# A change to a kernel

A Trainium2 kernel in Tile. Each change is traced through the code before it is run; then its result is given, and at the end why.

## The inputs

From the reference program:

~~~python
D_MODEL = 1024
BATCH = 1
SEQ = 512
DEPTH = 2
F32 = jnp.float32
N_MIXERS = 4
N_META = 16
EXPAND = 2
D_INNER = EXPAND * D_MODEL
RMS_EPS = 1e-6
LN_EPS = 1e-5
ROPE_THETA = 10000.0
Q_BLOCK = 128
HY_SHORT = 3
HY_EMB = 33
HY_BANDS = (HY_EMB - 1) // 2
HY_HIDDEN = 64
HY_SHORT_DECAY_PCT = 0.3
HY_LONG_DECAY_PCT = 1.5
HY_DECAY_TARGET = 1e-2
HY_FILTER_EPS = 1e-6
DA_HEAD_DIM = 64
DA_V_DIM = 2 * DA_HEAD_DIM
DA_HEADS = D_INNER // DA_V_DIM
DA_QK = DA_HEADS * 2 * DA_HEAD_DIM
DA_NORM_EPS = 1e-5
GDN_HEAD_DIM = 128
GDN_V_HEADS = D_INNER // GDN_HEAD_DIM
GDN_K_HEADS = GDN_V_HEADS // 2
GDN_QK = GDN_K_HEADS * GDN_HEAD_DIM
GDN_SHORT = 3
GDN_CHUNK = 64
CF_WIDTH = 31
N_A = (DEPTH + 3) // N_MIXERS
N_B = (DEPTH + 2) // N_MIXERS
N_C = (DEPTH + 1) // N_MIXERS
N_D = DEPTH // N_MIXERS
kernel_name = "hybrid_bidir_interleaved_encoder"
~~~

The reference program's inputs, by name, type and shape:

~~~text
x: float32 [1, 512, 1024]
meta: float32 [16, 1024]
norm_pre: float32 [2, 1024]
norm_post: float32 [2, 1024]
hy_w_in: float32 [1, 1024, 8192]
hy_b_in: float32 [1, 8192]
hy_conv_w: float32 [1, 3, 6144]
hy_conv_b: float32 [1, 6144]
hy_f_w1: float32 [1, 33, 64]
hy_f_b1: float32 [1, 64]
hy_f_w2: float32 [1, 64, 64]
hy_f_b2: float32 [1, 64]
hy_f_w3: float32 [1, 64, 64]
hy_f_b3: float32 [1, 64]
hy_f_w4: float32 [1, 64, 4096]
hy_f_freq: float32 [1, 64]
hy_skip: float32 [1, 2048]
hy_w_out: float32 [1, 2048, 1024]
da_w_in: float32 [1, 1024, 8192]
da_lambda: float32 [1, 4, 64]
da_subln: float32 [1, 128]
da_w_out: float32 [1, 2048, 1024]
gdn_w_in: float32 [0, 1024, 6208]
gdn_conv_w: float32 [0, 3, 4096]
gdn_a_log: float32 [0, 2, 16]
gdn_dt_bias: float32 [0, 2, 16]
gdn_o_norm: float32 [0, 128]
gdn_w_out: float32 [0, 2048, 1024]
cf_w_in: float32 [0, 1024, 6144]
cf_b_in: float32 [0, 6144]
cf_dw_w: float32 [0, 31, 2048]
cf_dw_b: float32 [0, 2048]
cf_ln_g: float32 [0, 2048]
cf_ln_b: float32 [0, 2048]
cf_w_out: float32 [0, 2048, 1024]
cf_b_out: float32 [0, 1024]
~~~

## The kernel

This version passes the check below. Parts that the changes do not touch are left out, as marked.

~~~python
import math
from contextlib import ExitStack
import numpy as np
import concourse.bass as bass
import concourse.tile as tile
from concourse import mybir
from concourse.masks import make_identity
F32 = mybir.dt.float32
F32R = mybir.dt.float32r
I32 = mybir.dt.int32
AF = mybir.ActivationFunctionType
ALU = mybir.AluOpType
AX = mybir.AxisListType
PSUM = bass.MemoryType.PSUM
DRAM = bass.MemoryType.DRAM
P = 128
T = 528
TH = 264
META = 16
S = 512
D = 1024
E = 2048
KT = 8
NCH = 8
HEADS = 16
KB = 106
KTS = (106, 106, 106, 106, 104)
LAM_INIT = 0.8 - 0.6 * math.exp(-0.3 * 1)
NFFT = 1024
def shape_constants():
# ... lines 31 to 34 left out
    st = np.arange(16, dtype=f) / f(15)
# ... lines 36 to 49 left out
    def rot(tt):
        x = (np.asarray(tt) + 0.5)[:, None] * om
        s = np.where(np.asarray(tt) % 2 == 0, 1.0, -1.0)[:, None]
        return np.cos(x) + np.sin(x), (np.cos(x) - np.sin(x)) * s
    ev, od = np.arange(0, 256, 2), np.arange(1, 256, 2)
    neg = np.r_[np.arange(-16, 0, 2), np.arange(-15, 0, 2)]
    r = [rot(ev), rot(od)]
    vbas = np.stack([[r[q][k] for q in (0, 1)] for k in (0, 1)]).transpose(2, 0, 1, 3)
    rn = np.concatenate(rot(neg), axis=1)
# ... lines 59 to 66 left out
    rope = np.stack([np.tile(np.cos(ang), (4, 1)), np.tile(np.concatenate([-np.sin(ang), np.sin(ang)]), (2, 1))],
                    axis=1)
    c = dict(feat=feat, decay=decay, dtail=dtail, hbas=hbas, vbas=vbas, nbas=nbas, ibas=ibas, rope=rope)
    return {k: np.ascontiguousarray(v, dtype=f) for k, v in c.items()}
def lay_out(inp):
    a = {k: np.asarray(v) for k, v in inp.items()}
# ... lines 73 to 78 left out
    def mtiles(w, order):
        w4 = w.reshape(KT, P, -1, P).transpose(2, 1, 0, 3)
        return w4[order]
    order = []
    for c in range(NCH):
# ... lines 84 to 102 left out
    heads = lambda w: w.reshape(KT, P, HEADS, P).transpose(2, 1, 0, 3)
    d["w_k"] = heads(wi[:, E:2 * E])
    d["w_q"] = heads(wi[:, :E])
    d["w_z"] = heads(wi[:, 3 * E:])
# ... lines 107 to 110 left out
    d["w_out1"] = a["da_w_out"][0].reshape(16, P, D)
    return {k: np.ascontiguousarray(v) for k, v in d.items()}
def view(t, off, *dims, parts=None):
    pd = list(t.ap[0])
    if parts is not None:
        pd = [pd[0], parts]
    return bass.AP(tensor=t.tensor, offset=t.offset + off, ap=[pd] + [list(x) for x in dims])
class Filler:
    def __init__(self, trunk, items):
        self.trunk, self.items, self.at, self.step = trunk, items, 0, 0
        self.tiles, self.credit = {}, 0.0
    def fetch(self, i):
        if i < len(self.items) and i not in self.tiles:
            self.tiles[i] = [self.trunk.wtile(src) for src in self.items[i][0]]
    def one(self):
        i = self.at
        srcs, steps = self.items[i]
        if self.step == 0:
            self.fetch(i)
        cost, body = steps[self.step]
        body(self.tiles[i])
        self.step += 1
        if self.step == 1:
# ... lines 134 to 138 left out
    def run(self, us, until=None):
        self.credit += us
        end = len(self.items) if until is None else until
        while self.credit > 0 and self.at < end:
            self.one()
    def upto(self, end):
        while self.at < end:
            self.one()
        self.credit = min(self.credit, 0.0)
class Trunk:
    def __init__(self, ctx, tc, I, out, dbg=None):
        self.ctx, self.tc, self.nc, self.I, self.out, self.dbg = ctx, tc, tc.nc, I, out, dbg
        self.n = 0
    def name(self, s):
        self.n += 1
        return f"{s}_{self.n}"
    def tl(self, pool, shape, dt, tag, **kw):
        return pool.tile(shape, dt, tag=tag, name=self.name(tag), **kw)
    def load(self, dst, src):
        self.nc.sync.dma_start(dst, src)
    def copy_parts(self, dst, src):
        self.nc.sync.dma_start(dst.bitcast(F32), src.bitcast(F32))
    def hi(self, dst, src):
        self.nc.scalar.copy(dst, src)
    def lo(self, dst, src, hi, eng=None):
        (eng or self.nc.vector).tensor_tensor(dst, src, hi.bitcast(F32), op=ALU.subtract)
    def rsqrt(self, dst, src, scale, eps, n, rows=P):
        v, p = self.nc.vector, self.small
        a = self.tl(p, [P, 8], F32, "rs_a")[:rows, :n]
        y = self.tl(p, [P, 8], F32, "rs_y")[:rows, :n]
        q = self.tl(p, [P, 8], F32, "rs_q")[:rows, :n]
        v.tensor_scalar(a, src, scale, eps, op0=ALU.mult, op1=ALU.add)
        v.tensor_scalar(y.bitcast(I32), a.bitcast(I32), 1, None, op0=ALU.logical_shift_right)
        v.tensor_scalar(y.bitcast(I32), y.bitcast(I32), -1, 0x5F3759DF, op0=ALU.mult, op1=ALU.add)
        v.tensor_scalar(a, a, -0.5, None, op0=ALU.mult)
        for i in range(3):
            v.tensor_tensor(q, y, y, op=ALU.mult)
            v.tensor_tensor(q, q, a, op=ALU.mult)
            v.scalar_tensor_tensor(dst if i == 2 else y, q, 1.5, y, op0=ALU.add, op1=ALU.mult)
    def square(self, pool, part, src, k):
        if k < 2:
            part[k] = self.tl(pool, [P, TH], F32, "sqa", bufs=4)
            self.nc.scalar.activation(part[k], src, AF.Square)
        else:
            sq = self.tl(pool, [P, T], F32, "E", bufs=3)[:, :TH]
            self.nc.scalar.activation(sq, src, AF.Square)
            (self.nc.gpsimd if k % 2 else self.nc.vector).tensor_tensor(part[k % 2], part[k % 2], sq, op=ALU.add)
    def ss_close(self, part):
        nc = self.nc
        ps = self.tl(self.psB, [P, 512], F32, "b")
        for j in range(0, TH, P):
            m = min(P, TH - j)
            for i in (0, 1):
                nc.tensor.matmul(ps[:m, j // P:j // P + 1], part[i][:, j:j + m], self.ones[:, 0:1],
                                 start=i == 0, stop=i == 1)
        ss = self.tl(self.small, [P, 8], F32, "ss")
        nc.vector.memset(ss, 1.0)
        nc.vector.tensor_copy(ss[:, 0:2], ps[:, 0:2])
        nc.vector.tensor_copy(ss[:TH - 2 * P, 2:3], ps[:TH - 2 * P, 2:3])
        r = self.tl(self.small, [P, 8], F32, "rms")
        self.rsqrt(r[:, 0:3], ss[:, 0:3], 1.0 / D, 1e-6, 3)
        rb = self.tl(self.psB, [P, 512], F32, "b")
        for j in range(0, TH, P):
            m = min(P, TH - j)
            dg = self.tl(self.small, [P, P], F32, "diag", bufs=4)
            nc.vector.tensor_scalar(dg[:m, :m], self.ident[:m, :m], r[:m, j // P:j // P + 1], None, op0=ALU.mult)
            nc.tensor.matmul(rb[:, j:j + m], self.ones[:m, :], dg[:m, :m], start=True, stop=True)
        return rb
    def run(self):
        ctx, tc, nc, I = self.ctx, self.tc, self.nc, self.I
        pool = lambda name, **kw: ctx.enter_context(tc.tile_pool(name=name, **kw))
        self.psA = pool("psA", bufs=2, space=PSUM)
        self.psB = pool("psB", bufs=4, space=PSUM)
        self.cst = pool("cst", bufs=1)
        self.small = pool("small", bufs=2)
        self.wp = pool("wp", bufs=3)
# ... lines 215 to 231 left out
    def wtile(self, src, eng=None):
        raw = self.tl(self.wp, [P, 1024], F32, "wr", bufs=2)
        self.load(raw, src)
        h = self.tl(self.wp, [P, 1024], F32R, "wh")
        l = self.tl(self.wp, [P, 1024], F32R, "wl")
        self.hi(h, raw)
        self.lo(l, raw, h, eng)
        return h, l
    def project(self, ps, wt, first, part):
        te = self.nc.tensor
        wh, wl = wt
        for k in range(4 * part, 4 * part + 4):
            wk = slice(k * P, (k + 1) * P)
            for q, (w, x) in enumerate(((wh, self.xh), (wh, self.xl), (wl, self.xh))):
                st, sp = (k == 0 and q == 0), (k == KT - 1 and q == 2)
                if first:
                    te.matmul(ps, w[:, wk], x[:, k, first:T], start=st, stop=sp)
                else:
                    for h in (0, 1):
                        te.matmul(ps[:, h, :TH], w[:, wk], x[:, k, h * TH:(h + 1) * TH], start=st, stop=sp)
    def project_half(self, out, wt, h):
        wh, wl = wt
        for k in range(KT):
            wk = slice(k * P, (k + 1) * P)
            for q, (w, x) in enumerate(((wh, self.xh), (wh, self.xl), (wl, self.xh))):
                self.nc.tensor.matmul(out, w[:, wk], x[:, k, h * TH:(h + 1) * TH],
                                      start=(k == 0 and q == 0), stop=(k == KT - 1 and q == 2))
    def hyena(self):
        tc, nc, I = self.tc, self.nc, self.I
        v, g, s, te = nc.vector, nc.gpsimd, nc.scalar, nc.tensor
        with ExitStack() as cx:
            pool = lambda name, **kw: cx.enter_context(tc.tile_pool(name=name, **kw))
# ... lines 264 to 291 left out
            with ExitStack() as fx:
                fpool = lambda name: fx.enter_context(tc.tile_pool(name=name, bufs=1))
# ... lines 294 to 297 left out
                with tc.tile_pool(name="pf", bufs=1) as pf:
# ... lines 299 to 323 left out
    def first_load(self, pf):
        rows = []
        for j in range(5):
            n = P if j < 4 else T - 4 * P
            t = self.tl(pf, [P, D], F32, "row", bufs=3)
            self.load(t[:n], self.I["h0"][j * P:j * P + n])
            rows.append(t[:n])
        xt = self.tl(pf, [P, KT, T], F32, "xt")
        for k in range(KT):
            self.load(xt[:, k], self.I["xT"][:, k])
        return rows, xt
    def first_norm(self, pf, pa, loaded):
        nc = self.nc
# ... lines 337 to 344 left out
        for h in (0, 1):
            rb = self.tl(self.psB, [P, 512], F32, "b")
            for j in range(5):
                n = P if j < 4 else T - 4 * P
                a, b = max(j * P, h * TH), min(j * P + n, (h + 1) * TH)
                if a < b:
# ... lines 351 to 355 left out
        for k in range(KT):
            xn = self.tl(pa, [P, T], F32, "cv", bufs=4)
            for h in (0, 1):
                sl = slice(h * TH, (h + 1) * TH)
                nc.vector.scalar_tensor_tensor(xn[:, sl], xt[:, k, sl], self.gains[:, 0, k:k + 1], rbs[h][:, :TH],
                                               op0=ALU.mult, op1=ALU.mult)
            self.hi(self.xh[:, k], xn)
            self.lo(self.xl[:, k], xn, self.xh[:, k])
    def in_items(self, pa, b_in, cw, cb2, c, kinds, res):
        return [([self.I["w_in0"][8 * c + idx]],
                 [(2.75, lambda w, idx=idx, part=part: self.in_tile(pa, b_in, cw, cb2, c, idx, w[0], res, part))
                  for part in (0, 1)]) for idx in kinds]
    def in_tile(self, pa, b_in, cw, cb2, c, idx, wt, res, part):
        nc = self.nc
        v, g, s, te = nc.vector, nc.gpsimd, nc.scalar, nc.tensor
        wh, wl = wt
        i, kind = (idx // 2, "vx"[idx % 2]) if idx < 4 else ((idx - 4) // 2, "yz"[idx % 2])
        mt = {"v": 32, "x": 16, "y": 0, "z": 48}[kind] + 2 * c + i
        if part == 0:
            res["ps"] = self.tl(self.psA, [P, 2, 512], F32, "a")
        ps = res["ps"]
        self.project(ps, wt, 0, part)
        if part == 0:
            return
        pv = ps[:, :, :TH]
        r2 = lambda t: t.rearrange("p (h t) -> p h t", h=2)
        if kind == "z":
# ... lines 383 to 386 left out
            res["G", i] = gt
            return
        u = self.tl(pa, [P, T + 2], F32, "u", bufs=2)
        g.memset(u[:, 0:1], 0.0)
        g.memset(u[:, T + 1:T + 2], 0.0)
        s.activation(r2(u[:, 1:T + 1]), pv, AF.Identity, bias=b_in[:, mt:mt + 1])
        y = self.tl(pa, [P, T], F32, "cv", bufs=4)
        s.activation(r2(y), pv, AF.Identity, bias=cb2[:, mt:mt + 1], scale=cw[:, 1, mt:mt + 1])
        v.scalar_tensor_tensor(y, u[:, 0:T], cw[:, 0, mt:mt + 1], y, op0=ALU.mult, op1=ALU.add)
        v.scalar_tensor_tensor(y, u[:, 2:T + 2], cw[:, 2, mt:mt + 1], y, op0=ALU.mult, op1=ALU.add)
# ... lines 397 to 402 left out
    def sine_layer(self, pool, ps, dst, fb, col, rows):
        v, s = self.nc.vector, self.nc.scalar
        shp = lambda t: t[:rows].rearrange("p (h t) -> p h t", h=2)
        a = self.tl(pool, [P, T], F32, "sa", bufs=1)
        k = self.tl(pool, [P, T], F32, "sk", bufs=1)
        v.tensor_scalar(shp(a), ps[:rows, :, :TH], fb[:rows, col:col + 1], fb[:rows, 0:1], op0=ALU.add, op1=ALU.mult)
        magic = 12582912.0
        v.tensor_scalar(k[:rows], a[:rows], 1.0 / (2 * math.pi), magic, op0=ALU.mult, op1=ALU.add)
# ... lines 411 to 418 left out
    def tables(self, pf, vb, nb, ib, hb):
        g, I = self.nc.gpsimd, self.I
        fl = lambda t: t.rearrange("p a b c -> p (a b c)")
        for a in (0, 1):
# ... lines 423 to 441 left out
    def net_load(self, pf):
        t = {}
        for n, shape in (("feat", [33, T]), ("f_w1", [33, 64]), ("f_w2", [64, 64]), ("f_w3", [64, P]), ("f_fb", [P, 4])):
            t[n] = self.tl(pf, shape, F32, n)
            self.load(t[n], self.I[n])
        return t
    def filter_net(self, pf, hs, t):
        cur = t["feat"]
        for li, (w, rows) in enumerate((("f_w1", 64), ("f_w2", 64), ("f_w3", P))):
            ps = self.tl(self.psA, [P, 2, 512], F32, "a")
            for h in (0, 1):
                self.nc.tensor.matmul(ps[:rows, h, :TH], t[w], cur[:, h * TH:(h + 1) * TH], start=True, stop=True)
            nxt = self.tl(pf, [rows, T], F32, "hd", bufs=2)
            self.sine_layer(pf, ps, nxt, t["f_fb"], li + 1, rows)
            cur = nxt
        self.hi(hs, cur)
        self.lo(hs[64:], cur[64:], hs[64:])
    def filters(self, ph, hs, hb, dtl, rnt, dpf, dpb, hsp, run):
        nc = self.nc
        v, g, s = nc.vector, nc.gpsimd, nc.scalar
        odd = self.tl(self.acc, [P, 2, 2, 4, 256], F32R, "acc")
        even = self.tl(ph, [P, 2, 2, 4, 256], F32R, "pm2")
# ... lines 464 to 496 left out
    def taps(self, ph, c, hs, part):
        nc, I = self.nc, self.I
        v, g, s, te = nc.vector, nc.gpsimd, nc.scalar, nc.tensor
        pmh, pml = part
        w4 = self.tl(ph, [P, 2, 256], F32, "w4")
# ... lines 502 to 512 left out
        for q in range(4):
            dec = self.tl(ph, [P, 256], F32, "dec", bufs=3)
            self.load(dec, I["decay"][c][:, q])
            ps = self.tl(self.psB, [P, 512], F32, "b")
            s0 = 256 * (q % 2) + q // 2
            lhs = hs[:, s0:s0 + 255:2]
# ... lines 519 to 525 left out
            if q == 0:
                v.tensor_tensor(ab, pa[:, 0], pa[:, 1], op=ALU.max)
                v.tensor_tensor(pm[0:1, 0], pm[0:1, 0], pm[0:1, 1], op=ALU.add)
                v.tensor_scalar(pm[0:1, 0], pm[0:1, 0], 0.5, None, op0=ALU.mult)
            else:
                v.tensor_tensor(pa[:, 0], pa[:, 0], pa[:, 1], op=ALU.max)
                g.tensor_tensor(ab, ab, pa[:, 0], op=ALU.add)
            self.hi(pmh[:, :, q], pm)
            self.lo(pml[:, :, q], pm, pmh[:, :, q], g if q % 2 else v)
        return w4h, w4l, ab
    def tap_sums(self, c, got, hs, dtl, tail, nrm):
        te = self.nc.tensor
        w4h, w4l, ab = got
        pst = self.tl(self.psB, [P, 512], F32, "b")
        for pm in (0, 1):
            for i in (0, 1):
# ... lines 542 to 549 left out
    def tap_transform(self, ph, jt, hb, part, dst):
        nc = self.nc
        v, s = nc.vector, nc.scalar
        ho = self.tl(ph, [P, 4, 256], F32, "ho", bufs=2)
        ps = self.tl(self.psA, [P, 2, 512], F32, "a")
        for a in (0, 1):
            for par in (0, 1):
# ... lines 557 to 568 left out
    def long_conv(self, pb, c, st, vb, nb, ib, rnt, dpf, dpb, hsp, skip, vn, run, need):
        nc, I = self.nc, self.I
        v, g, s, te = nc.vector, nc.gpsimd, nc.scalar, nc.tensor
        hf = []
        for jt in (0, 1):
            h = self.tl(pb, [P, 2, 2, 256], F32, "H", bufs=2)
            self.load(h.rearrange("p a b c -> p (a b) c"), hsp[:, jt])
            hf.append(h)
        pse = self.tl(self.psB, [P, 512], F32, "b")
        pso = self.tl(self.psB, [P, 512], F32, "b")
        psn = self.tl(self.psB, [P, 512], F32, "b")
        for i in (0, 1):
            v1 = st["v1", i]
# ... lines 582 to 592 left out
            for pm in (0, 1):
                o = slice(pm * 256 + i * P, pm * 256 + (i + 1) * P)
                te.transpose(pse[:, o], f[:, pm, 0:128], self.ident)
                te.transpose(pso[:, o], f[:, pm, 128:256], self.ident)
                te.transpose(psn[:16, o], f[:, pm, 256:272], self.ident)
        vh, vl = [], []
        for ps in (pse, pso):
# ... lines 600 to 610 left out
        for jt in (0, 1):
            xs = []
            for r in (0, 1):
                ps = self.tl(self.psB, [P, 512], F32, "b")
                n = 0
                for q in (0, 1):
# ... lines 617 to 636 left out
            for q, t in ((0, t1), (1, t4)):
                self.hi(h[:, q], t)
                self.lo(l[:, q], t, h[:, q])
            zh.append(h)
            zl.append(l)
        run(14.0)
        gs = []
        for i in (0, 1):
            ct = 2 * c + i
            pq = []
            for q in (0, 1):
                ps = self.tl(self.psB, [P, 512], F32, "b")
                n = 0
                for r in (0, 1):
                    for jt in (0, 1):
                        a = slice(i * P, (i + 1) * P)
                        for (zz, bb) in ((zh, ib[0]), (zh, ib[1]), (zl, ib[0])):
                            te.matmul(ps[:, :272], zz[jt][:, r, q, a], bb[:, r, jt], start=(n == 0), stop=(n == 11))
                            n += 1
                pq.append(ps)
            v1 = st["v1", i]
            psb = self.tl(pb, [P, 272], F32, "Ps", bufs=1)
            rn, mrn = rnt[:, 0, ct:ct + 1], rnt[:, 1, ct:ct + 1]
            s.activation(psb, pq[0][:, :272], AF.Copy, scale=rn)
            y = self.tl(pb, [P, T], F32, "y", bufs=2)
            v.scalar_tensor_tensor(y[:, 0:T:2], pq[1][:, 0:264], rn, psb[:, 0:264], op0=ALU.mult, op1=ALU.add)
            v.scalar_tensor_tensor(y[:, 511:0:-2], pq[1][:, 0:256], mrn, psb[:, 0:256], op0=ALU.mult, op1=ALU.add)
            v.scalar_tensor_tensor(y[:, 513:T:2], pq[1][:, 264:272], mrn, psb[:, 264:272], op0=ALU.mult, op1=ALU.add)
            for dp, o0, sg, vo, yo in ((dpf, 15, (1, -1), 16, 512), (dpb, 15, (-1, 1), 16 + 512, 0)):
                pr = self.tl(pb, [P, 16, 16], F32, "cr", bufs=1)
                g.tensor_tensor(pr, view(dp, ct * 31 + o0, [sg[0], 16], [sg[1], 16]),
                                view(v1, vo, [0, 16], [1, 16]), op=ALU.mult)
                rd = self.tl(pb, [P, 16], F32, "rd", bufs=2)
                v.tensor_reduce(rd, pr, axis=AX.X, op=ALU.add)
                v.tensor_tensor(y[:, yo:yo + 16], y[:, yo:yo + 16], rd, op=ALU.add)
            v.scalar_tensor_tensor(y, v1[:, 16:], skip[:, ct:ct + 1], y, op0=ALU.mult, op1=ALU.add)
            if i == 0:
                need()
            g.tensor_tensor(y, y, st["G", i], op=ALU.mult)
            gh = self.tl(pb, [P, T], F32R, "gh", bufs=2)
            gl = self.tl(pb, [P, T], F32R, "gl", bufs=2)
            self.hi(gh, y)
            self.lo(gl, y, gh)
            gs.append((gh, gl))
        st["g"] = gs
        run(1000.0)
    def out_items(self, c, st):
        step = lambda w, dt: self.out_tile(c, st, w, dt)
        last = c == NCH - 1
        if last:
            steps = [(0.7, lambda w, dt=dt, h=h: self.out_half(c, st, w, dt, h)) for h in (0, 1) for dt in range(KT)]
        else:
            steps = [(1.4, lambda w, dt=dt: step(w, dt)) for dt in range(KT)]
        return [([self.I["w_out0"][2 * c + i] for i in (0, 1)], steps)]
    def out_half(self, c, st, ws, dt, h):
        nc = self.nc
        gs = st["g"]
        ps = self.tl(self.psB, [P, 512], F32, "b")
        sl = slice(h * TH, (h + 1) * TH)
        for i in (0, 1):
            for q, (a, b) in enumerate(((0, 0), (0, 1), (1, 0))):
                nc.tensor.matmul(ps[:, :TH], ws[i][a][:, dt * P:(dt + 1) * P], gs[i][b][:, sl],
                                 start=(i == 0 and q == 0), stop=(i == 1 and q == 2))
        ya = self.yacc[:, dt, sl]
        nc.vector.tensor_tensor(ya, ya, ps[:, :TH], op=ALU.add)
    def out_tile(self, c, st, ws, dt):
        nc = self.nc
        gs = st["g"]
        ps = self.tl(self.psA, [P, 2, 512], F32, "a")
        for i in (0, 1):
            for q, (a, b) in enumerate(((0, 0), (0, 1), (1, 0))):
                for h in (0, 1):
                    nc.tensor.matmul(ps[:, h, :TH], ws[i][a][:, dt * P:(dt + 1) * P],
                                     gs[i][b][:, h * TH:(h + 1) * TH],
                                     start=(i == 0 and q == 0), stop=(i == 1 and q == 2))
        ya = self.yacc[:, dt].rearrange("p (h t) -> p h t", h=2)
        if c == 0:
            nc.scalar.copy(ya, ps[:, :, :TH])
        else:
            nc.vector.tensor_tensor(ya, ya, ps[:, :, :TH], op=ALU.add)
    def boundary(self, pc, steps):
        nc, I = self.nc, self.I
        v, g, s = nc.vector, nc.gpsimd, nc.scalar
        sls = [slice(h * TH, (h + 1) * TH) for h in (0, 1)]
        xts = []
        for k in range(KT):
            xt = self.tl(pc, [P, T], F32, "pp", bufs=8)
            self.load(xt, I["xT"][:, k])
            xts.append(xt)
        rb = [None, None]
        for h, sl in enumerate(sls):
            part = [None, None]
            for k in range(KT):
                self.square(pc, part, self.yacc[:, k, sl], k)
            rb[h] = self.ss_close(part)
        for h, sl in enumerate(sls):
            part = [None, None]
            for k in range(KT):
                ya = self.yacc[:, k, sl]
                v.scalar_tensor_tensor(ya, ya, self.gains[:, 1, k:k + 1], rb[h][:, :TH], op0=ALU.mult, op1=ALU.mult)
                (v if k % 2 else g).tensor_tensor(ya, ya, xts[k][:, sl], op=ALU.add)
                self.square(pc, part, ya, k)
            rb[h] = self.ss_close(part)
        for h, sl in enumerate(sls):
            for k in range(KT):
                xn = self.tl(pc, [P, T], F32, "ev", bufs=2)[:, :TH]
                v.scalar_tensor_tensor(xn, self.yacc[:, k, sl], self.gains[:, 2, k:k + 1], rb[h][:, :TH],
                                       op0=ALU.mult, op1=ALU.mult)
                self.hi(self.xh[:, k, sl], xn)
                self.lo(self.xl[:, k, sl], xn, self.xh[:, k, sl])
            for step in steps:
                step(h)
    def turn_back(self, pc, tt, hh):
        pt = self.tl(self.psB, [P, 512], F32, "b")
        for k in range(4):
            self.nc.tensor.transpose(pt[:, k * P:(k + 1) * P],
                                     self.yacc[:, 4 * hh + k, META + tt * P:META + (tt + 1) * P], self.ident)
        ho = self.tl(pc, [P, S], F32, "th", bufs=1)
        self.nc.scalar.copy(ho, pt)
        self.load(self.h1d[tt, :, hh * 512:(hh + 1) * 512], ho)
    def attention(self):
        tc, nc, I = self.tc, self.nc, self.I
        v, g, s, te = nc.vector, nc.gpsimd, nc.scalar, nc.tensor
        r2 = lambda t: t.rearrange("p (h t) -> p h t", h=2)
        with ExitStack() as cx:
            pool = lambda name, **kw: cx.enter_context(tc.tile_pool(name=name, **kw))
            k1 = pool("k1", bufs=1)
            pc = pool("pc", bufs=2)
            rope = self.tl(k1, [P, 2, T], F32, "rope")
            self.load(rope, I["rope"])
            gp = self.tl(k1, [P, D], F32, "gp")
            self.load(gp, view(I["gpost"], 0, [1, D]).with_ap([[0, P], [1, D]]) if False else
                      bass.AP(tensor=I["gpost"].tensor, offset=0, ap=[[0, P], [1, D]]))
            sub = self.tl(k1, [P, 1], F32, "sub")
            self.load(sub, I["subln"])
            v.tensor_scalar(sub, sub, 0.5 * (1.0 - LAM_INIT), None, op0=ALU.mult)
            lv = self.tl(k1, [1, 4, 64], F32, "lv")
            self.load(lv, I["lam"])
            lp = self.tl(k1, [1, 2, 64], F32, "lp")
            v.tensor_tensor(lp, lv[:, 0::2], lv[:, 1::2], op=ALU.mult)
            l2 = self.tl(k1, [1, 4], F32, "l2")
            v.tensor_reduce(l2[:, 0:2], lp, axis=AX.X, op=ALU.add)
            s.activation(l2[:, 0:2], l2[:, 0:2], AF.Exp)
            v.tensor_tensor(l2[:, 2:3], l2[:, 1:2], l2[:, 0:1], op=ALU.subtract)
            v.tensor_scalar(l2[:, 2:3], l2[:, 2:3], LAM_INIT, None, op0=ALU.subtract)
            ps = self.tl(self.psB, [P, 512], F32, "b")
            te.matmul(ps[:, 0:1], self.ones[0:1, :], l2[:, 2:3], start=True, stop=True)
            nlam = self.tl(k1, [P, 1], F32, "nlam")
            v.tensor_copy(nlam, ps[:, 0:1])
            pairs = [{} for _ in range(HEADS // 2)]
            hs = [{"pair": pairs[h // 2], "h": h} for h in range(HEADS)]
            items, first = [], {}
            kq = lambda h: self.k_items(pc, hs[h], rope) + self.q_items(pc, hs[h], rope)
            for h in range(HEADS + 1):
                first[h] = len(items)
                if h + 1 < HEADS:
                    items += kq(h + 1)
                if 0 < h < HEADS:
                    items += self.z_items(pc, hs[h])
                if h % 2 == 0 and h < HEADS:
                    items += self.v_items(pc, h // 2, pairs[h // 2])
                if h == 0:
                    items.append(([], [(0.5, lambda w, tt=tt, hh=hh: self.turn_back(pc, tt, hh))
                                       for tt in range(4) for hh in (0, 1)]))
                if h % 2 == 1 and 3 <= h < HEADS - 1:
                    items += self.o_items((h - 3) // 2, pairs[(h - 3) // 2])
                if h == HEADS:
                    items += self.o_items(6, pairs[6])
            first[HEADS + 1] = len(items)
            items += self.o_items(7, pairs[7], lambda tt: self.finish(tt, gp, h1s[tt]))
            fill = Filler(self, items)
            self.boundary(pc, self.first_head(pc, hs[0], rope))
            for h in range(HEADS + 1):
                if h == 1:
                    self.yo = self.tl(self.acc, [P, 4, D], F32, "acc")
                fill.upto(first[h])
                self.attend(pc, hs[h] if h < HEADS else None, hs[h - 1] if h else None,
                            hs[h - 2] if h > 1 else None, sub, nlam, lambda us, h=h: fill.run(us, first[h + 1]))
            self.gate_out(pc, hs[HEADS - 1])
            h1s = []
            for tt in range(4):
                h1 = self.tl(pc, [P, D], F32, ("ks", "qs")[tt % 2], bufs=2)
                self.load(h1, self.h1d[tt])
                h1s.append(h1)
            fill.upto(len(items))
    def finish(self, tt, gp, h1):
        v, g, s = self.nc.vector, self.nc.gpsimd, self.nc.scalar
        y = self.yo[:, tt]
        sq = self.tl(self.wp, [P, D], F32, "wr", bufs=2)
        ss = self.tl(self.small, [P, 8], F32, "ss1")
        s.activation(sq, y, AF.Square, accum_out=ss[:, 0:1])
        r = self.tl(self.small, [P, 8], F32, "rms")
        self.rsqrt(r[:, 0:1], ss[:, 0:1], 1.0 / D, 1e-6, 1)
        for hh in (0, 1):
            sl = slice(hh * 512, (hh + 1) * 512)
            v.scalar_tensor_tensor(y[:, sl], y[:, sl], r[:, 0:1], gp[:, sl], op0=ALU.mult, op1=ALU.mult)
            (g if hh == 0 else v).tensor_tensor(y[:, sl], y[:, sl], h1[:, sl], op=ALU.add)
            self.load(self.out[tt * P:(tt + 1) * P, sl], y[:, sl])
    def first_head(self, pc, st, rope):
        wk, wq, wz = [self.wtile(self.I[n][0]) for n in ("w_k", "w_q", "w_z")]
        pk, pq = [self.tl(self.psA, [P, 2, 512], F32, "a") for _ in (0, 1)]
        def keys(h):
            self.project_half(pk[:, h, :TH], wk, h)
            if h == 1:
                self.k_split(pc, st, self.rotate(pc, pk[:, :, :TH], rope, 0, T, 1.0))
        def queries(h):
            self.project_half(pq[:, h, :TH], wq, h)
            if h == 1:
                self.q_split(pc, st, self.rotate(pc, pq[:, :, :TH], rope, 0, T, 0.125)[:, META:])
        def gates(h):
            ps = self.tl(self.psB, [P, 512], F32, "b")
            self.project_half(ps[:, :TH], wz, h)
            if h == 0:
                st["z"] = self.tl(pc, [P, S], F32, "zg", bufs=2)
            a, b = (META, TH) if h == 0 else (0, TH)
            o = h * (TH - META)
            self.z_gate(pc, ps[:, a:b], st["z"][:, o:o + b - a])
        return [keys, queries, gates]
    def k_items(self, pc, st, rope):
        def body(w, part):
            v, s = self.nc.vector, self.nc.scalar
            if part == 0:
                st["pk"] = self.tl(self.psA, [P, 2, 512], F32, "a")
            ps = st["pk"]
            self.project(ps, w[0], 0, part)
            if part == 0:
                return
            self.k_split(pc, st, self.rotate(pc, ps[:, :, :TH], rope, 0, T, 1.0))
        return [([self.I["w_k"][st["h"]]], [(2.7, lambda w, part=part: body(w, part)) for part in (0, 1)])]
    def k_split(self, pc, st, o):
        v = self.nc.vector
        ks = st["ks"] = self.tl(pc, [P, 2, T], F32R, "ks", bufs=2)
        a, b = slice(0, 64), slice(64, P)
        self.hi(ks[a, 0], o[a])
        self.hi(ks[b, 1], o[b])
        v.tensor_tensor(ks[b, 0], o[a], ks[a, 0].bitcast(F32), op=ALU.subtract)
        v.tensor_tensor(ks[a, 1], o[b], ks[b, 1].bitcast(F32), op=ALU.subtract)
    def q_items(self, pc, st, rope):
        def body(w, part):
            if part == 0:
                st["pq"] = self.tl(self.psB, [P, 512], F32, "b")
            ps = st["pq"]
            self.project(ps, w[0], META, part)
            if part == 0:
                return
            self.q_split(pc, st, self.rotate(pc, ps, rope, META, S, 0.125))
        return [([self.I["w_q"][st["h"]]], [(2.6, lambda w, part=part: body(w, part)) for part in (0, 1)])]
    def q_split(self, pc, st, o):
        qs = st["qs"] = self.tl(pc, [P, 2, S], F32R, "qs", bufs=2)
        ql = st["ql"] = self.tl(pc, [P, S], F32R, "ql", bufs=2)
        a, b = slice(0, 64), slice(64, P)
        self.hi(qs[a, 0], o[a])
        self.hi(qs[b, 1], o[b])
        self.lo(ql[a], o[a], qs[a, 0])
        self.lo(ql[b], o[b], qs[b, 1])
        self.hi(qs[b, 0], o[a])
        self.hi(qs[a, 1], o[b])
    def rotate(self, pc, ps, rope, n0, n, scale):
        v, g, s = self.nc.vector, self.nc.gpsimd, self.nc.scalar
        shp = (lambda t: t.rearrange("p (h t) -> p h t", h=2)) if n == T else (lambda t: t)
        x = self.tl(pc, [P, T], F32, "ev", bufs=2)[:, :n]
        y = self.tl(pc, [P, T], F32, "ev2", bufs=2)[:, :n]
        s.activation(shp(x), ps, AF.Copy, scale=scale)
        for blk in range(4):
            o, i = slice(32 * blk, 32 * blk + 32), slice(32 * (blk ^ 1), 32 * (blk ^ 1) + 32)
            s.activation(shp(y[o]), ps[i], AF.Copy, scale=scale)
        v.tensor_tensor(x, x, rope[:, 0, n0:], op=ALU.mult)
        v.tensor_tensor(y, y, rope[:, 1, n0:], op=ALU.mult)
        g.tensor_tensor(x, x, y, op=ALU.add)
        return x
    def v_items(self, pc, u, st):
        def body(wv, j):
            te = self.nc.tensor
            if j == 0:
                st["vh"] = self.tl(pc, [KB, 5, 256], F32R, "vh", bufs=2)
                st["vl"] = self.tl(pc, [KB, 5, 256], F32R, "vl", bufs=2)
            n = KTS[j]
            ps = self.tl(self.psB, [P, 512], F32, "b")
            for k in range(KT):
                wk = slice((k % 4) * 256, (k % 4) * 256 + 256)
                for q, (x, w) in enumerate(((self.xh, 0), (self.xh, 1), (self.xl, 0))):
                    te.matmul(ps[:n, :256], x[:, k, j * KB:j * KB + n], wv[k // 4][w][:, wk],
                              start=(k == 0 and q == 0), stop=(k == KT - 1 and q == 2))
            self.hi(st["vh"][:n, j], ps[:n, :256])
            self.lo(st["vl"][:n, j], ps[:n, :256], st["vh"][:n, j])
        return [([self.I["w_v"][u, i] for i in (0, 1)],
                 [(2.6, lambda w, j=j: body(w, j)) for j in range(5)])]
    def z_items(self, pc, st):
        def body(w, part):
            if part == 0:
                st["pz"] = self.tl(self.psB, [P, 512], F32, "b")
            ps = st["pz"]
            self.project(ps, w[0], META, part)
            if part == 0:
                return
            st["z"] = self.tl(pc, [P, S], F32, "zg", bufs=2)
            self.z_gate(pc, ps, st["z"])
        return [([self.I["w_z"][st["h"]]], [(2.6, lambda w, part=part: body(w, part)) for part in (0, 1)])]
    def z_gate(self, pc, ps, z):
        th = self.tl(pc, [P, S], F32, "th", bufs=1)[:, :z.shape[-1]]
        self.nc.scalar.activation(th, ps, AF.Tanh, scale=0.5)
        self.nc.vector.scalar_tensor_tensor(z, th, 1.0, ps, op0=ALU.add, op1=ALU.mult)
    def o_items(self, u, st, then=None):
        def body(ws, tt):
            gs = st["g"]
            for h in (0, 1):
                sl = slice(h * 512, (h + 1) * 512)
                ps = self.tl(self.psB, [P, 512], F32, "b")
                for i in (0, 1):
                    for q, (a, b) in enumerate(((0, 0), (0, 1), (1, 0))):
                        self.nc.tensor.matmul(ps, gs[i][a][:, tt * P:(tt + 1) * P], ws[i][b][:, sl],
                                              start=(i == 0 and q == 0), stop=(i == 1 and q == 2))
                if u == 0:
                    self.nc.scalar.copy(self.yo[:, tt, sl], ps)
                else:
                    self.nc.vector.tensor_tensor(self.yo[:, tt, sl], self.yo[:, tt, sl], ps, op=ALU.add)
            if then:
                then(tt)
        return [([self.I["w_out1"][2 * u + i] for i in (0, 1)],
                 [(2.7, lambda w, tt=tt: body(w, tt)) for tt in range(4)])]
    def attend(self, pc, new, old, older, sub, nlam, run):
        if new:
            new["s0"] = self.tl(self.small, [P, 4], F32, "s0")
            new["pr"] = []
        if old:
            self.turn(pc, old, 0)
        for i in range(4):
            if new:
                self.scores(pc, new, i, nlam)
            run(2.7)
            if older and i == 0:
                self.gate_out(pc, older)
            if old:
                self.turn(pc, old, i + 1)
                self.weigh(pc, old, i)
            run(2.7)
        if old:
            self.weigh(pc, old, 4)
            self.gate_in(pc, old, sub)
            run(2.7)
            self.gate_norm(pc, old)
        run(1000.0)
    def scores(self, pc, st, qt, nlam):
        v, s, te = self.nc.vector, self.nc.scalar, self.nc.tensor
        r2 = lambda t: t.rearrange("p (h t) -> p h t", h=2)
        s0, pr = st["s0"], st["pr"]
        ks, qs, ql = st["ks"], st["qs"], st["ql"]
        es = []
        sm = self.tl(self.small, [P, 4], F32, "sm")
        for mp in (0, 1):
            ps = self.tl(self.psA, [P, 2, 512], F32, "a")
            own = slice(64 * mp, 64 * mp + 64)
            tq = slice(qt * P, (qt + 1) * P)
            for h in (0, 1):
                te.matmul(ps[:, h, :TH], qs[:, mp, tq], ks[:, mp, h * TH:(h + 1) * TH], start=True, stop=False)
            for h in (0, 1):
                te.matmul(ps[:, h, :TH], ql[own, tq], ks[own, mp, h * TH:(h + 1) * TH], start=False, stop=True)
            mx = self.tl(self.small, [P, 1], F32, "mx")
            v.tensor_reduce(mx, ps[:, :, :TH], axis=AX.XY, op=ALU.max, negate=True)
            e = self.tl(pc, [P, T], F32, "E", bufs=3)
            s.activation(r2(e), ps[:, :, :TH], AF.Exp, bias=mx,
                         accum_out=s0[:, qt:qt + 1] if mp == 0 else sm[:, 0:1])
            es.append(e)
        v.reciprocal(sm[:, 1:2], sm[:, 0:1])
        v.scalar_tensor_tensor(sm[:, 2:3], s0[:, qt:qt + 1], nlam, sm[:, 1:2], op0=ALU.mult, op1=ALU.mult)
        p = self.tl(pc, [P, T], F32, "pp", bufs=8)
        v.scalar_tensor_tensor(p, es[1], sm[:, 2:3], es[0], op0=ALU.mult, op1=ALU.add)
        pr.append(p)
    def turn(self, pc, st, j):
        n = KTS[j]
        pt = self.tl(self.psB, [P, 512], F32, "b")
        for qt in range(4):
            self.nc.tensor.transpose(pt[:n, qt * P:(qt + 1) * P], st["pr"][qt][:, j * KB:j * KB + n], self.ident)
        h = self.tl(pc, [KB, S], F32R, "ph", bufs=2)
        l = self.tl(pc, [KB, S], F32R, "pl", bufs=2)
        self.hi(h[:n], pt[:n])
        self.lo(l[:n], pt[:n], h[:n])
        st["w", j] = h, l
    def weigh(self, pc, st, j):
        te = self.nc.tensor
        cs = slice((st["h"] % 2) * P, (st["h"] % 2) * P + P)
        vh, vl = st["pair"]["vh"], st["pair"]["vl"]
        if j == 0:
            st["po"] = self.tl(self.psB, [P, 512], F32, "b")
        po = st["po"]
        n = KTS[j]
        h, l = st["w", j]
        te.matmul(po, vh[:n, j, cs], h[:n], start=(j == 0), stop=False)
        te.matmul(po, vh[:n, j, cs], l[:n], start=False, stop=False)
        te.matmul(po, vl[:n, j, cs], h[:n], start=False, stop=(j == 4))
    def gate_in(self, pc, st, sub):
        s = self.nc.scalar
        sq = st["sq"] = self.tl(pc, [P, S], F32, "th", bufs=1)
        s.activation(sq, st["po"], AF.Square)
        ot = st["ot"] = self.tl(pc, [P, S], F32, "ot", bufs=2)
        s.activation(ot, st["po"], AF.Copy, scale=sub)
        i0 = st["i0"] = self.tl(self.small, [P, 4], F32, "i0")
        self.nc.vector.reciprocal(i0, st["s0"])
    def gate_norm(self, pc, st):
        v, te = self.nc.vector, self.nc.tensor
        pss = self.tl(self.psB, [P, 512], F32, "b")
        for qt in range(4):
            te.matmul(pss[:, qt:qt + 1], st["sq"][:, qt * P:(qt + 1) * P], self.ones[:, 0:1], start=True, stop=True)
# ... lines 1040 to 1051 left out
    def gate_out(self, pc, st):
        v, g, te = self.nc.vector, self.nc.gpsimd, self.nc.tensor
        pb = self.tl(self.psB, [P, 512], F32, "b")
        for qt in range(4):
            te.matmul(pb[:, qt * P:(qt + 1) * P], self.ones, st["dg"][qt], start=True, stop=True)
        ot = st["ot"]
        v.tensor_tensor(ot, ot, pb, op=ALU.mult)
        g.tensor_tensor(ot, ot, st["z"], op=ALU.mult)
        gh = self.tl(pc, [P, S], F32R, "gh", bufs=3)
        gl = self.tl(pc, [P, S], F32R, "gl", bufs=3)
        self.hi(gh, ot)
        self.lo(gl, ot, gh)
        st["pair"].setdefault("g", []).append((gh, gl))
def kernel(**inputs):
    import concourse.bacc as _bacc
    from concourse.bass_utils import run_bass_kernel_spmd as _run
    arrays = lay_out(inputs)
    nc = _bacc.Bacc("TRN2", target_bir_lowering=False, num_devices=1)
    I = {k: nc.dram_tensor("in_" + k, v.shape, mybir.dt.from_np(v.dtype), kind="ExternalInput").ap()
         for k, v in arrays.items()}
    out = nc.dram_tensor("out_0", (S, D), F32, kind="ExternalOutput").ap()
    with tile.TileContext(nc) as tc, ExitStack() as ctx:
        Trunk(ctx, tc, I, out).run()
    r = _run(nc, [{"in_" + k: v for k, v in arrays.items()}], core_ids=[0])
    return r.results[0]["out_0"].reshape(1, S, D)
~~~

## The check

Each version is built for the chip and then run in the instruction-level simulator with its race detector on. The run must end, and the outputs must be finite and agree with the reference within bounds. A version can fail by a data race, a semaphore race, a deadlock, NaN or inf, wrong values, a read of memory that it has not written, or a refusal by the build. The simulator fills memory that was never written with NaN and refuses most reads of bytes that still belong to an earlier tile. Tile gives a tile its slot at its first write; tiles of one tag take their slots in the order in which the code first writes them, while other ready work may be reordered; a deadlock over slots is found when the kernel is built. The race detector takes semaphore waits and drains, with what follows from them, as order. Queue order serves between TensorE's matmuls and transposes, except in the row-tile case below; on another engine it does not order a compute instruction's write after an earlier compute instruction's read, whatever the distance. It also counts as data races, when nothing orders them, two engines on one PSUM bank and 32-partition quadrant, reads included; two matmuls from different row tiles of one tiling mode into one bank and quadrant; and two Pool instructions in which different Q7 cores both read or both write the same 16 partitions, the cores being counted from each operand's start partition. A wait on an engine's compute instruction covers its earlier compute instructions. Most reads of SBUF or PSUM bytes last written under another tensor's name are refused, padding included.

## Change 1, to the kernel above

~~~diff
--- before.py
+++ after.py
@@ -834,15 +834,19 @@
             self.load(self.out[tt * P:(tt + 1) * P, sl], y[:, sl])
     def first_head(self, pc, st, rope):
         wk, wq, wz = [self.wtile(self.I[n][0]) for n in ("w_k", "w_q", "w_z")]
-        pk, pq = [self.tl(self.psA, [P, 2, 512], F32, "a") for _ in (0, 1)]
+        xk, xq = self.rotate_tiles(pc), self.rotate_tiles(pc)
+        def part(w, xy, h, scale):
+            ps = self.tl(self.psA, [P, 2, 512], F32, "a")[:, 0]
+            self.project_half(ps[:, :TH], w, h)
+            self.rotate_in(xy, ps[:, :TH], slice(h * TH, (h + 1) * TH), scale)
         def keys(h):
-            self.project_half(pk[:, h, :TH], wk, h)
+            part(wk, xk, h, 1.0)
             if h == 1:
-                self.k_split(pc, st, self.rotate(pc, pk[:, :, :TH], rope, 0, T, 1.0))
+                self.k_split(pc, st, self.rotate(xk, rope, 0, T))
         def queries(h):
-            self.project_half(pq[:, h, :TH], wq, h)
+            part(wq, xq, h, 0.125)
             if h == 1:
-                self.q_split(pc, st, self.rotate(pc, pq[:, :, :TH], rope, 0, T, 0.125)[:, META:])
+                self.q_split(pc, st, self.rotate(xq, rope, 0, T)[:, META:])
         def gates(h):
             ps = self.tl(self.psB, [P, 512], F32, "b")
             self.project_half(ps[:, :TH], wz, h)
@@ -853,16 +857,15 @@
             self.z_gate(pc, ps[:, a:b], st["z"][:, o:o + b - a])
         return [keys, queries, gates]
     def k_items(self, pc, st, rope):
-        def body(w, part):
-            v, s = self.nc.vector, self.nc.scalar
-            if part == 0:
-                st["pk"] = self.tl(self.psA, [P, 2, 512], F32, "a")
-            ps = st["pk"]
-            self.project(ps, w[0], 0, part)
-            if part == 0:
-                return
-            self.k_split(pc, st, self.rotate(pc, ps[:, :, :TH], rope, 0, T, 1.0))
-        return [([self.I["w_k"][st["h"]]], [(2.7, lambda w, part=part: body(w, part)) for part in (0, 1)])]
+        def body(w, h):
+            ps = self.tl(self.psB, [P, 512], F32, "b")
+            self.project_half(ps[:, :TH], w[0], h)
+            if h == 0:
+                st["xk"] = self.rotate_tiles(pc)
+            self.rotate_in(st["xk"], ps[:, :TH], slice(h * TH, (h + 1) * TH), 1.0)
+            if h == 1:
+                self.k_split(pc, st, self.rotate(st["xk"], rope, 0, T))
+        return [([self.I["w_k"][st["h"]]], [(2.7, lambda w, h=h: body(w, h)) for h in (0, 1)])]
     def k_split(self, pc, st, o):
         v = self.nc.vector
         ks = st["ks"] = self.tl(pc, [P, 2, T], F32R, "ks", bufs=2)
@@ -879,7 +882,9 @@
             self.project(ps, w[0], META, part)
             if part == 0:
                 return
-            self.q_split(pc, st, self.rotate(pc, ps, rope, META, S, 0.125))
+            xy = self.rotate_tiles(pc)
+            self.rotate_in(xy, ps, slice(0, S), 0.125)
+            self.q_split(pc, st, self.rotate(xy, rope, META, S))
         return [([self.I["w_q"][st["h"]]], [(2.6, lambda w, part=part: body(w, part)) for part in (0, 1)])]
     def q_split(self, pc, st, o):
         qs = st["qs"] = self.tl(pc, [P, 2, S], F32R, "qs", bufs=2)
@@ -891,17 +896,20 @@
         self.lo(ql[b], o[b], qs[b, 1])
         self.hi(qs[b, 0], o[a])
         self.hi(qs[a, 1], o[b])
-    def rotate(self, pc, ps, rope, n0, n, scale):
-        v, g, s = self.nc.vector, self.nc.gpsimd, self.nc.scalar
-        shp = (lambda t: t.rearrange("p (h t) -> p h t", h=2)) if n == T else (lambda t: t)
-        x = self.tl(pc, [P, T], F32, "ev", bufs=2)[:, :n]
-        y = self.tl(pc, [P, T], F32, "ev2", bufs=2)[:, :n]
-        s.activation(shp(x), ps, AF.Copy, scale=scale)
+    def rotate_tiles(self, pc):
+        return [self.tl(pc, [P, T], F32, n, bufs=2) for n in ("ev", "ev2")]
+    def rotate_in(self, xy, ps, sl, scale):
+        s = self.nc.scalar
+        x, y = xy
+        s.activation(x[:, sl], ps, AF.Copy, scale=scale)
         for blk in range(4):
             o, i = slice(32 * blk, 32 * blk + 32), slice(32 * (blk ^ 1), 32 * (blk ^ 1) + 32)
-            s.activation(shp(y[o]), ps[i], AF.Copy, scale=scale)
-        v.tensor_tensor(x, x, rope[:, 0, n0:], op=ALU.mult)
-        v.tensor_tensor(y, y, rope[:, 1, n0:], op=ALU.mult)
+            s.activation(y[o, sl], ps[i], AF.Copy, scale=scale)
+    def rotate(self, xy, rope, n0, n):
+        v, g = self.nc.vector, self.nc.gpsimd
+        x, y = [t[:, :n] for t in xy]
+        v.tensor_tensor(x, x, rope[:, 0, n0:n0 + n], op=ALU.mult)
+        v.tensor_tensor(y, y, rope[:, 1, n0:n0 + n], op=ALU.mult)
         g.tensor_tensor(x, x, y, op=ALU.add)
         return x
     def v_items(self, pc, u, st):
~~~

### Trace

1. The diff, hunk by hunk.
- Hunk 1, `first_head`: `pk`, `pq` go. `xk`, `xq` are each a pair of tiles, tags "ev" and "ev2", [128, 528] fp32, `bufs=2`, pool `pc`. `part` takes a new psA tile "a" per call, uses bank `[:, 0]`, and copies half h into the pair at once. `rotate` runs at h == 1.
- Hunk 2, `k_items`: one psB tile "b" per half replaces the psA tile held over two steps; the pair `st["xk"]` is made at h == 0 and filled over two steps.
- Hunk 3, `q_items`: the pair is made at part 1, filled over columns 0:512, then rotated.
- Hunk 4: `rotate` splits into `rotate_tiles`, `rotate_in` (five ScalarE copies) and `rotate` (two VectorE multiplies, one GpSimd add); `rope[:, 0, n0:]` becomes `n0:n0 + n`.

2. Who else uses tag "ev" in `pc`? The third loop of `boundary`:
`xn = self.tl(pc, [P, T], F32, "ev", bufs=2)[:, :TH]`, for each k in 0..7, followed by `for step in steps: step(h)`. The pool is the same: `self.boundary(pc, self.first_head(pc, hs[0], rope))`. The default of `tl` passes `tag=tag`, so `xn`, `xk[0]` and `xq[0]` share two slots. Each `xn` is written by `scalar_tensor_tensor` and read by `hi` and `lo`; it is released after those two.

3. The old order on "ev". h = 0: xn tiles 0..7 rotate through two slots; `keys(0)` and `queries(0)` wrote PSUM only. h = 1: xn tiles 8..15; then `keys(1)` took x through `rotate`, and `queries(1)` took the second x. No long-lived "ev" tile spanned the h = 1 xn loop, which is why two slots sufficed.

4. The new order on "ev". The `tile()` calls at the head of `first_head` take no slot; the slot comes at the first write. First writes in code order:
- h = 0, k = 0..7: xn0..xn7, each released after its `hi`/`lo`.
- `keys(0)`: `s.activation(x[:, sl], ps, AF.Copy, scale=scale)` writes `xk[0][:, 0:264]`. One slot is taken.
- `queries(0)`: the same line writes `xq[0][:, 0:264]`. The second slot is taken.
- `gates(0)`: tags "b", "zg", "th"; nothing on "ev".
- h = 1, k = 0: xn8 needs a slot. Both are held.

5. Can either slot be released before xn8 is written? A tile's release depends on all of its accessors. The accessors of `xk[0]` include the h = 1 copy into columns 264:528, the multiply and add in `rotate`, and the reads of `o` in `k_split`. The h = 1 copy reads `ps[:, :TH]`, written by `project_half(ps[:, :TH], w, 1)`, whose matmuls read `x[:, k, h * TH:(h + 1) * TH]`, that is `xh[:, k, 264:528]` and `xl[:, k, 264:528]` for k = 0..7. Those bytes are written in the h = 1 loop by `self.hi(self.xh[:, k, sl], xn)` and `self.lo(self.xl[:, k, sl], xn, ...)`, which read xn8..xn15. So the release of `xk[0]` needs xn8 written. `xq[0]` has the same chain: `queries(1)`, `project_half(..., wq, 1)`, `xh[:, 0, 264:528]`, xn8. The cycle: xn8 needs a slot, each slot needs a half-1 projection, each projection needs xn8.

6. Can reordering break the cycle? An escape would be xn8..xn15 written before `queries(0)` takes the second slot, since their inputs (`yacc`, `rb[1]`) are ready early. Tiles of one tag are first written in the order the code writes them: xn7, `xk[0]`, `xq[0]`, xn8. xn8 therefore comes after both, on every schedule. With `xk[0]` alone held, one slot would remain and xn8..xn15 would pass through it singly; the second pair removes that slot. The slot deadlock is certain, and such a deadlock is found at build.

7. Tag "ev2". In the printed lines only `rotate_tiles` uses it. `xk[1]` and `xq[1]` take both slots at h = 0 and are released after `g.tensor_tensor(x, x, y, op=ALU.add)`. The next "ev2" tile belongs to `k_items` for head 1, traced after `boundary`. No cycle of its own arises, though both releases sit behind the chain in step 5.

8. psA in `first_head`. Four tiles in order keys(0), queries(0), keys(1), queries(1), two slots of two banks. Each is released after its five ScalarE reads in `rotate_in`, so the third tile takes the first one's slot without depending on later work, other than the copies' need for "ev" slots already traced. The output is 264 fp32 columns, within one 512-column bank; `start=(k == 0 and q == 0)` opens each group. Only written columns `[:, :TH]` are read, and only ScalarE reads them, after the matmuls.

9. `k_items` on psB, four slots. During `attend` the long-lived tile is `po`, first written in `weigh(old, 0)` and released after `gate_in`. `pq` or `pz` lives over two filler steps, but items run in sequence, so a k step never falls between the parts of a q or z item. The k tile is written and read inside one step. Worst case: `po`, one k tile, one `pt` or `pb`: three of four, and the short ones release without later work.

10. "ev" in the head loop. Items run k(h=0), k(h=1), q(0), q(1). `xk` takes a slot at k(0) and is released after `k_split` in k(1); `xy` takes the other at q(1) and is released after `q_split`. `scores`, `turn`, `weigh` and the gate functions in print use tags "E", "pp", "ph", "pl", "th", "ot", "gh", "gl". Part of `gate_norm` is left out. Head 1 and head 15 follow the same pattern with at most two live tiles, each finished in its own item.

11. Coverage and indices. Keys: halves 0:264 and 264:528 cover all 528 columns read by `rotate(xk, rope, 0, T)`; blocks 0..3 with `blk ^ 1` write partitions 0:32, 32:64, 64:96, 96:128 of y from 32:64, 0:32, 96:128, 64:96. Queries: `slice(0, S)` writes 0:512, `t[:, :n]` reads 0:512, rope slice 16:528 equals the old `n0:`. `project_half` sums k = 0..7 with the three hi/lo products, the same terms as `project` over two parts. ScalarE reads PSUM and writes fp32 SBUF, which is legal; GpSimd touches only SBUF tiles x and y, both from partition 0. The values are unchanged, and no tile shape or `bufs` grows.

12. Weighing. The arithmetic, indices and PSUM use hold in steps 8 to 11. The one fault is in steps 4 to 6: `xk[0]` and `xq[0]` hold both "ev" slots from h = 0, while xn8 in `boundary` needs one before either can be released. It is certain on every schedule and precedes any run. The forecast is a deadlock over slots, reported when the kernel is built.

Verdict before the run: it deadlocks (chance of passing: 3 in 100).

### Result

The version deadlocked.

~~~text
DeadlockException: Deadlock detected!
Tile wr_1356_8844 (needed by I-8845, InstDMACopy from kernel.py::158) is waiting for a slot of tag 'wr' of pool 'wp' (bufs=2); all of that tag's slots are held by wr_1336_8726, wr_1342_8764.
Tile wh_1337_8728 (needed by I-8730, InstTensorCopy from kernel.py::162) is waiting for a slot of tag 'wh' of pool 'wp' (bufs=3); all of that tag's slots are held by wh_1207_8134, wh_1210_8140, wh_1213_8146.
Tile ev_1312_8563 (needed by I-8564, InstTensorScalarPtr from kernel.py::743) is waiting for a slot of tag 'ev' of pool 'pc' (bufs=2); all of that tag's slots are held by ev_1215_8150, ev_1217_8152.
If the tiles on a line above must be live at the same time, raise bufs= for their tag or give some of them another tag.
  line 1081, in kernel: with tile.TileContext(nc) as tc, ExitStack() as ctx:
~~~

## Trying a fix

Steps 4 to 6 found this fault. `ev_1215_8150` and `ev_1217_8152` are `xk[0]` and `xq[0]`; `ev_1312_8563` is xn8 of `boundary`. The "wh" line names the three weights awaiting half 1. Giving `xn` the existing tag "E" adds no storage, unlike a third "ev" slot.

~~~diff
--- before.py
+++ after.py
@@ -740,5 +740,5 @@
         for h, sl in enumerate(sls):
             for k in range(KT):
-                xn = self.tl(pc, [P, T], F32, "ev", bufs=2)[:, :TH]
+                xn = self.tl(pc, [P, T], F32, "E", bufs=3)[:, :TH]
                 v.scalar_tensor_tensor(xn, self.yacc[:, k, sl], self.gains[:, 2, k:k + 1], rb[h][:, :TH],
                                        op0=ALU.mult, op1=ALU.mult)
~~~

The `xn` tiles no longer need "ev". On "E" they follow the tiles of `square`, whose readers do not need `xn`, and precede the exponentials of `scores`; each is released after `hi` and `lo`. Shape and `bufs` match the existing tag, so the pool does not grow. The half-1 projections can then run and release the weights. What remains is a second fault hidden by this one, in psB pressure or left-out lines, which appears unlikely. Chance of passing: 92 in 100.

The patched version passed the check.

The pass confirms that `xn` on "E" breaks the cycle on "ev" and that no second fault appears in the simulator; the patched version was not run on a chip. The patch cures the fault for the check and keeps every hunk of the change. The `xn` tiles now share three slots with the tiles of `square`, first written before them, and the exponentials of `scores`, first written after them. Raising "ev" to three slots is another place to mend, at the cost of storage, and was not tried. The forecast before the run rested in part on left-out lines.

## Why change 1 failed

Tile's rule decides the case: a tile takes its slot at its first write, in code order within a tag, and gives it back only after all its accessors. In the original kernel `pk` and `pq` kept half 0 in PSUM, and `rotate` first took an "ev" slot after the last `xn` of the h = 1 loop, so no "ev" tile was held across that loop.

On a chip. The build stops while the instructions are being ordered, so no program exists and nothing reaches a chip.

The trace in hindsight. Steps 4 to 6 decided it and hold. Step 4 set the order of first writes on "ev", step 5 closed the cycle through `xh[:, k, 264:528]`, and step 6 excluded reordering. Steps 9 and 10 rested in part on left-out lines of `gate_norm`, and step 9 also on `one`. The patched version keeps the change's hunks, so its pass bears out, for the check, the psA, psB, "ev2", coverage and index points of steps 7 to 11. The trace did not foresee the 'wh' and 'wr' waits, which follow from the same cycle.

To carry over. When a change moves a tile's first write earlier so that it stays live across later code, in a loop or not, list every tile of that pool and tag first written in between. If the held tiles fill `bufs`, test whether their release depends on one of those later tiles.
